# A change to a kernel

A Trainium2 kernel in Tile. Each change is traced through the code before it is run; then its result is given, and at the end why.

## The inputs

From the reference program:

~~~python
D_MODEL = 1024
BATCH = 1
SEQ = 1024
DEPTH = 2
GRID_W = 64
CTX_LEN = 256
EPS = 1e-6
N_MOD = 6
RET_HEADS = 4
RET_DK = 128
RET_DV = 128
RET_CHUNK = 128
ROPE_BASE = 10000.0
FNET_GROUPS = 4
FNET_CH = 128
DN_HEADS = 4
DN_DK = 128
DN_DV = 128
DN_CHUNK = 64
DN_CONV = 3
SGU_GROUPS = 4
SGU_CH = 128
SGU_CHUNK = 128
MOE_GROUPS = 4
MOE_EXP_PER_GROUP = 8
MOE_EXPERTS = MOE_GROUPS * MOE_EXP_PER_GROUP
MOE_TOP_K = 2
MOE_HIDDEN = 512
MOE_BLOCK = 128
RET_QK = RET_HEADS * RET_DK
RET_V = RET_HEADS * RET_DV
FNET_W = FNET_GROUPS * FNET_CH
E_K = RET_QK
E_V = 2 * RET_QK
E_G = 2 * RET_QK + RET_V
E_F = 2 * RET_QK + 2 * RET_V
EVEN_IN = E_F + FNET_W
EVEN_MIX = RET_V + FNET_W
DN_QK = DN_HEADS * DN_DK
DN_V = DN_HEADS * DN_DV
SGU_W = SGU_GROUPS * SGU_CH
O_K = DN_QK
O_V = 2 * DN_QK
O_Z = 2 * DN_QK + DN_V
O_A = O_Z + DN_V
O_U = O_A + 4 * DN_HEADS
O_S = O_U + SGU_W
ODD_IN = O_S + SGU_W
ODD_MIX = DN_V + SGU_W
kernel_name = 'hybrid_prefix_diffusion_block'
F32 = jnp.float32
~~~

The reference program's inputs, by name, type and shape:

~~~text
x: float32 [1, 1024, 1024]
c: float32 [1, 1024]
ctx: float32 [1, 256, 1024]
c_ctx: float32 [1024]
norm1_w: float32 [2, 1024]
norm2_w: float32 [2, 1024]
ada_w: float32 [2, 1024, 6144]
ada_b: float32 [2, 6144]
even_w_in: float32 [1, 1024, 2560]
ret_decay_logit: float32 [1, 2, 4]
ret_gn_w: float32 [1, 512]
even_w_out: float32 [1, 1024, 1024]
odd_w_in: float32 [1, 1024, 3088]
dn_conv_w: float32 [1, 3, 1536]
dn_a_log: float32 [1, 2, 4]
dn_dt_bias: float32 [1, 2, 4]
dn_norm_w: float32 [1, 128]
sgu_w: float32 [1, 4, 128, 128]
sgu_b: float32 [1, 4, 128]
odd_w_out: float32 [1, 1024, 1024]
router_g_w: float32 [2, 1024, 4]
router_g_b: float32 [2, 4]
router_e_w: float32 [2, 1024, 32]
router_e_b: float32 [2, 32]
moe_w_gate: float32 [2, 32, 1024, 512]
moe_w_up: float32 [2, 32, 1024, 512]
moe_w_down: float32 [2, 32, 512, 1024]
final_norm_w: float32 [1024]
~~~

## The kernel

This version passes the check below. Parts that the changes do not touch are left out, as marked.

~~~python
import math
from contextlib import ExitStack
import numpy as np
import concourse.bass as bass
import concourse.tile as tile
from concourse import mybir
F32 = mybir.dt.float32
F32R = mybir.dt.float32r
BF16 = mybir.dt.bfloat16
F16 = mybir.dt.float16
I32 = mybir.dt.int32
AF = mybir.ActivationFunctionType
OP = mybir.AluOpType
# ... lines 14 to 16 left out
P = 128
D = 1024
KD = D // P
NCTX = 256
NLAT = 1024
NTOK = NCTX + NLAT
EPS = 1e-6
BLKS = [(0, 256), (256, 512), (768, 512)]
ORDER1 = [5, 6, 4, 7, 3, 8, 2, 9]
CHAIN0, CHAIN = 1, 3.2
LEAD = 5
# ... lines 28 to 84 left out
class Ordered:
    def __init__(self, emit, nc):
        self.tensor, self.vector, self.scalar = [InOrder(emit, e) for e in (nc.tensor, nc.vector, nc.scalar)]
        self.gpsimd, self.sync = nc.gpsimd, nc.sync
class Emit:
# ... lines 90 to 92 left out
    def copy_act(self, out, in_, scale=1.0):
        self.nc.scalar.activation(out, in_, AF.Copy, scale=scale)
    def rsqrt(self, pool, x, n, name, scale=1.0, eps=EPS, fill=iter(())):
        v = self.nc.vector
        xe = pool.tile([P, n], F32, name=name + "_x", tag=name + "_x")
        xh = pool.tile([P, n], F32, name=name + "_h", tag=name + "_h")
        y = pool.tile([P, n], F32, name=name + "_y", tag=name + "_y")
        s = pool.tile([P, n], F32, name=name + "_s", tag=name + "_s")
        si = pool.tile([P, n], I32, name=name + "_i", tag=name + "_i")
        v.tensor_scalar(out=xe, in0=x, scalar1=scale, scalar2=eps, op0=OP.mult, op1=OP.add)
        v.tensor_scalar(out=xh, in0=xe, scalar1=-0.5, scalar2=None, op0=OP.mult)
        v.tensor_scalar(out=si, in0=xe.bitcast(I32), scalar1=1, scalar2=None, op0=OP.logical_shift_right)
        v.tensor_scalar(out=y.bitcast(I32), in0=si, scalar1=-1.0, scalar2=float(0x5F3759DF), op0=OP.mult, op1=OP.add)
        next(fill, 0)
        for _ in range(3):
            v.tensor_tensor(out=s, in0=y, in1=y, op=OP.mult)
            next(fill, 0)
            v.tensor_tensor(out=s, in0=s, in1=xh, op=OP.mult)
            next(fill, 0)
            v.scalar_tensor_tensor(out=y, in0=s, scalar=1.5, in1=y, op0=OP.add, op1=OP.mult)
            next(fill, 0)
        return y
    def after(self, inst, other):
        self.tc.add_manual_dep(inst.ins, other.ins.name, mybir.DependencyInfo(mybir.DependencyClass.NoSync, mybir.DependencyReason.DATA), reason="order")
    def split(self, pool, raw, shape, name, after=None):
        hi = pool.tile(shape, F32R, name=name + "h", tag=name + "h")
        lo = pool.tile(shape, F32R, name=name + "l", tag=name + "l")
        a = self.nc.scalar.activation(hi, raw, AF.Copy)
        b = self.nc.vector.tensor_tensor(out=lo, in0=raw, in1=hi.bitcast(F32), op=OP.subtract)
# ... lines 122 to 127 left out
        m(ps, lhsT=lh, rhs=rh, start=start, stop=False)
        m(ps, lhsT=lh, rhs=rl, start=False, stop=False)
        m(ps, lhsT=ll, rhs=rh, start=False, stop=stop)
    def run(self, upto=99):
        tc, nc = self.tc, self.nc
        with ExitStack() as st:
# ... lines 134 to 138 left out
            self.xs = [self.t["ctx"][0, 0:128], self.t["ctx"][0, 128:256]] + [self.t["x"][0, i * 128:(i + 1) * 128] for i in range(8)]
            self.rawn = 2112
            self.tags = {"op": ("op", 2), "lg": ("lg", 1)}
            with tc.tile_pool(name="raw", bufs=4, reuse_waits="tile") as self.raw:
# ... lines 143 to 153 left out
            self.raw = self.wring
            self.layer1()
            self.moe(1, 2)
            self.wst.close()
# ... lines 158 to 187 left out
    def ada_steps(self, layer, blk, pool, ps):
        nc, t = self.nc, self.t
        box = {}
        def step(k):
            w = self.raw.tile([P, self.rawn], F32, name="raw", tag="raw")[:, 0:2048]
# ... lines 193 to 225 left out
    def bcast(self, pool, src, name, bufs=None):
        r = pool.tile([P, D], F32, name=name, tag=name, bufs=bufs)
        self.nc.sync.dma_start(r, src.to_broadcast([P, D]))
        return r
    def mod_row(self, layer, which, i):
        return self.mods[layer][which:which + 1, i * D:(i + 1) * D]
    def mod_scale(self, pool, layer, w, which, i, name):
        a = self.bcast(pool, self.mod_row(layer, which, i), name)
# ... lines 234 to 238 left out
    def transpose_in(self, ps, x, xt):
        nc = self.nc
        for half in range(2):
# ... lines 242 to 244 left out
            nc.scalar.activation(xt[:, half * 4:half * 4 + 4, :], tp, AF.Copy)
    def norm_T(self, wk, ps, x):
        nc = self.nc
        junk = wk.tile([P, D], BF16, name="junk", tag="junk", bufs=1)
        ss = wk.tile([P, 1], F32, name="ss", tag="ss", bufs=2)
        nc.scalar.activation(junk, x, AF.Square, accum_out=ss)
        r = self.rsqrt(wk, ss, 1, "nr", scale=1.0 / D)
# ... lines 252 to 255 left out
    def modulate(self, layer, i, hT, xt):
# ... lines 257 to 259 left out
        hi, lo = [h[:, :, o:o + P] for h in hT[b]]
# ... lines 261 to 263 left out
        nc.scalar.activation(hi, xt, AF.Copy)
# ... lines 265 to 268 left out
    def wpiece(self, pool, W, c0, n=2):
        nc = self.nc
        raw = self.raw.tile([P, self.rawn], F32, name="raw", tag="raw")[:, 0:KD * n * P].rearrange("p (k c) -> p k c", k=KD)
        nc.sync.dma_start(raw, W[:, c0:c0 + n * P].rearrange("(k p) c -> p k c", p=P))
        for m in range(n):
            yield self.split(pool, raw[:, :, m * P:(m + 1) * P], [P, KD, P], "w")
    def layer0_a(self):
# ... lines 276 to 284 left out
        with ExitStack() as st:
            self.hst = ExitStack()
            h01 = pool(self.hst, name="hT", bufs=1)
            self.ada_begin(pool(st, name="ada", bufs=1))
            h2 = pool(st, name="hT2", bufs=1)
            hT = [tuple((h2 if b == 2 else h01).tile([P, KD, n], F32R, name=f"hT{x}{b}") for x in "hl") for b, (t0, n) in enumerate(BLKS)]
            f = lambda a: a.rearrange("p k n -> p (k n)").rearrange("p (i k n) -> p i k n", k=4, n=512)
            h0, h1 = [[f(x) for x in hT[b]] for b in range(2)]
            self.wo_at = {1: [x[:, 0] for x in h0], 0: [x[:, 0] for x in h1], 3: [x[:, 1] for x in h1]}
            wsp = pool(st, name="w", bufs=3)
            sg = pool(st, name="sg", bufs=2)
            ps = pool(st, name="ips", bufs=1, space=PSUM)
            bg = []
            with ExitStack() as s2:
                wk = pool(s2, name="nx", bufs=1)
                wv = pool(s2, name="wv", bufs=1)
                def xload(i):
                    x = wk.tile([P, D], F32, name="x", tag="x", bufs=4)
                    nc.sync.dma_start(x, self.xs[i])
# ... lines 304 to 306 left out
                def wv_half(h):
                    raw = self.raw.tile([P, self.rawn], F32, name="raw", tag="raw")[:, 0:2048].rearrange("p (k c) -> p k c", k=KD)
                    nc.sync.dma_start(raw, W[:, 1024 + h * 256:1280 + h * 256].rearrange("(k p) c -> p k c", p=P))
                    c = slice(h * 256, h * 256 + 256)
                    nc.scalar.activation(wvh[:, :, c], raw, AF.Copy)
                    nc.vector.tensor_tensor(out=wvl[:, :, c], in0=raw, in1=wvh[:, :, c].bitcast(F32), op=OP.subtract)
                xt = {}
                for i, f in enumerate(self.ada_steps(0, 0, sg, ps)):
# ... lines 315 to 319 left out
                self.modulate(0, 0, hT, xt.pop(0))
                wv_half(1)
                xt[2] = self.norm_T(wk, ps, xload(2))
                self.modulate(0, 1, hT, xt.pop(1))
                for blk in ((0, 1), (0, 2), (1, 0), (1, 1), (1, 2)):
                    bg += self.ada_steps(*blk, sg, ps)
                for i in range(10):
                    if i + 3 < 10:
                        xt[i + 3] = self.norm_T(wk, ps, xload(i + 3))
                    if i + 2 < 10:
                        self.modulate(0, i + 2, hT, xt.pop(i + 2))
                    b, o = self.place(i)
                    acc = ps.tile([P, 512], F32, name="acc", tag="acc", bufs=4)
                    for c in (slice(0, 256), slice(256, 512)) if i == 0 else (slice(0, 512),):
                        for k in range(KD):
                            self.mm3(acc[:, c], hT[b][0][:, k, o:o + P], hT[b][1][:, k, o:o + P], wvh[:, k, c], wvl[:, k, c], k == 0, k == KD - 1)
                    e = sg.tile([P, 512], F32, name="e", tag="e")
                    nc.scalar.activation(e, acc, AF.Copy)
                    nc.gpsimd.dma_start(self.v_d[i * P:(i + 1) * P, :], e)
                    if i >= 5:
                        bg.pop(0)()
            self.inproj0(st, hT, W, wsp, sg, ps, bg, pool)
    def inproj0(self, st, hT, W, wsp, sg, ps, bg, pool):
        tc, nc, t = self.tc, self.nc, self.t
        rp = pool(st, name="rp", bufs=1)
        fst = ExitStack()
# ... lines 346 to 355 left out
        seq = [(w, ch) for w in "fgkq" for ch in range(4)]
        for g in range(4):
            ch_todo.setdefault(g + 1, []).append(lambda g=g: ch_todo.setdefault(g + 2, []).insert(0, self.fnet(g, ft[g], fp, ps, chcs, tok, tokc)))
# ... lines 359 to 361 left out
        units = [(s, b) for s in range(14) for b in range(3)] + [(s, b) for b in range(3) for s in (14, 15)]
        w = {}
        for u, (s, b) in enumerate(units):
            what, ch = seq[s]
            t0, n = BLKS[b]
            if b == 0:
                if what == "k" and ch == 0:
                    fst.close()
                    rope = rp.tile([P, 2, NLAT], F32, name="rope", tag="tab")
                    nc.sync.dma_start(rope[:, 0, :], t["k_rope_c"])
                    nc.sync.dma_start(rope[:, 1, :], t["k_rope_s"])
                if what == "q" and ch == 0:
                    ret = self.ret_begin(ps)
                if ch % 2 == 0:
                    pieces = self.wpiece(wsp, W, cols[what] + ch * P)
                w[s] = next(pieces)
                if what == "f":
                    ft[ch] = fp.tile([P, NTOK], F32, name="ft", tag="ft")
            wh, wl = w[s]
            acc = ps.tile([P, 512], F32, name="acc", tag="acc", bufs=4)
            for k in range(KD):
                self.mm3(acc[:, 0:n], wh[:, k, :], wl[:, k, :], hT[b][0][:, k, :], hT[b][1][:, k, :], k == 0, k == KD - 1)
            if what == "f":
                nc.scalar.activation(ft[ch][:, t0:t0 + n], acc[:, 0:n], AF.Copy)
            else:
                self.evac0(what, ch, b, t0, n, acc, sg, rope)
            if bg and (b or s % 2):
                bg.pop(0)()
            if ret:
                ret.pop(0)()
            if s == 15 and b < 2:
                self.wo.update(self.load_wout(None, t["even_w_out"][0], self.wsc, [(1,), (0, 3)][b], self.wo_at))
            if b == 2:
                for f in ch_todo.pop(s, []):
# ... lines 396 to 398 left out
    def evac0(self, what, ch, b, t0, n, acc, sg, rope):
        nc = self.nc
        e = sg.tile([P, 512], F32, name="e", tag="e")
        dst = {"q": self.qT_d, "k": self.kT_d, "g": self.gT_d}[what]
        if what in "qk" and b > 0:
            l0 = t0 - NCTX
            a = sg.tile([P, 512], F32, name="ra", tag="ra", bufs=1)
# ... lines 406 to 409 left out
        else:
            nc.scalar.activation(e[:, 0:n], acc[:, 0:n], AF.Silu if what == "g" else AF.Copy)
        nc.gpsimd.dma_start(dst[ch * P:(ch + 1) * P, t0:t0 + n], e[:, 0:n])
    def fnet(self, g, ft, fp, ps, chcs, tok, tokc):
# ... lines 414 to 419 left out
        for c2 in range(5):
# ... lines 421 to 423 left out
            nc.scalar.activation(ac if c2 == 0 else X[:, 2 * c2 - 2:2 * c2, :], p, AF.Copy)
# ... lines 425 to 460 left out
        def tokens():
            yT = fp.tile([P, 8, 256], F32, name="fx", tag="fx").rearrange("p a b -> p (a b)")[:, 0:NTOK]
            for q in range(3):
# ... lines 464 to 473 left out
                nc.scalar.activation(o, p[:, 0:n, :], AF.Copy)
            nc.gpsimd.dma_start(self.yT_d[g * P:(g + 1) * P, :], yT)
        return tokens
    def decay_tables(self, pool, tmp):
# ... lines 478 to 481 left out
        nc.scalar.activation(lg, lg, AF.Exp, scale=-1.0)
        nc.scalar.activation(lg, lg, AF.Ln, bias=1.0)
        v.tensor_scalar(out=lg, in0=lg, scalar1=-1.0, scalar2=None, op0=OP.mult)
        pk = tmp.tile([P, D], F32, name="dtab")
# ... lines 486 to 493 left out
        nc.scalar.activation(self.gch, lg, AF.Exp, scale=128.0)
        E = tmp.tile([P, 2, 4, P], F32, name="dtab2")
        for d in range(2):
            v.tensor_scalar(out=self.wfb[:, 4 * d:4 * d + 4], in0=lg[:, 4 * d:4 * d + 4], scalar1=pos[:, d:d + 1], scalar2=None, op0=OP.mult)
            for h in range(4):
                nc.scalar.activation(self.rowd[:, d, h], row1[:, d * P:(d + 1) * P], AF.Exp, scale=lg[:, 4 * d + h:4 * d + h + 1])
                nc.scalar.activation(E[:, d, h], dist, AF.Exp, scale=lg[:, 4 * d + h:4 * d + h + 1])
# ... lines 501 to 505 left out
    def ret_begin(self, ps):
        tc, nc = self.tc, self.nc
        self.b0 = ExitStack()
        b0 = self.b0.enter_context(tc.tile_pool(name="b0", bufs=1, side="right", reuse_waits="tile"))
        self.SB_d = self.dr.tile([10, P, 512], F32, name="SB_d")
        with tc.tile_pool(name="dtp", bufs=1, side="right", reuse_waits="tile") as tmp:
            self.decay_tables(b0, tmp)
        wk = self.wk0 = self.b0.enter_context(tc.tile_pool(name="wk0", bufs=2, side="right", reuse_waits="tile"))
        order = [1, 0] + list(range(9, 1, -1))
        st = [None]
        def step(j):
            n, nn = order[j], order[j + 1]
# ... lines 518 to 546 left out
    def layer0_b(self):
        tc, nc, t = self.tc, self.nc, self.t
        pool = lambda s, **k: s.enter_context(tc.tile_pool(reuse_waits="tile", **k))
        with ExitStack() as st:
# ... lines 551 to 555 left out
            for s in range(12):
# ... lines 557 to 561 left out
                if 0 < s < 11:
                    o[s - 1] = self.outproj(0, wk, ps, s - 1, *m.pop(s - 1), wo)
                if s > 1:
                    self.router(0, wk, ps, s - 2, *o.pop(s - 2))
                    if s - 2 in (2, 5, 7, 9):
                        self.route_part(ps, *{2: (0, 3, "kv"), 5: (3, 3, "kv"), 7: (6, 2, "kv"), 9: (8, 2, "sc")}[s - 2])
        self.b0.close()
        self.hst.close()
    def load_wout(self, pool, W, scales, qs=(1, 0, 3, 2), at={}):
        nc = self.nc
        wo = {}
        for q in qs:
            nh, kh = divmod(q, 2)
            raw = self.raw.tile([P, self.rawn], F32, name="raw", tag="raw")[:, 0:2048].rearrange("p (k c) -> p k c", k=4)
            nc.sync.dma_start(raw, W[kh * 512:(kh + 1) * 512, nh * 512:(nh + 1) * 512].rearrange("(k p) c -> p k c", p=P))
            hi, lo = at.get(q) or [pool.tile([P, 4, 512], F32R, name=f"wo{x}{q}") for x in "hl"]
            if scales[kh * 4] is None:
                nc.scalar.activation(hi, raw, AF.Copy)
                nc.vector.tensor_tensor(out=lo, in0=raw, in1=hi.bitcast(F32), op=OP.subtract)
            else:
                for k in range(4):
                    s = scales[kh * 4 + k]
                    nc.scalar.activation(hi[:, k], raw[:, k], AF.Copy, scale=s)
                    nc.vector.scalar_tensor_tensor(out=lo[:, k], in0=raw[:, k], scalar=s, in1=hi[:, k].bitcast(F32), op0=OP.mult, op1=OP.subtract)
            wo[nh, kh] = (hi, lo)
        return wo
    def mid_setup(self, layer, b1):
        nc, t = self.nc, self.t
        self.modp = b1
        self.x1_d = self.dr.tile([NTOK, D], F32, name=f"x1_d{layer}")
        self.h2_t0 = 2 * layer
        self.h2_d = self.dr.tile([NTOK - 2 * layer * P, D], F32, name=f"h2_d{layer}")
        self.wr = b1.tile([P, KD, 36], F32, name="wr")
        nc.sync.dma_start(self.wr[:, :, 0:4], t["router_g_w"][layer].rearrange("(k p) c -> p k c", p=P))
        nc.sync.dma_start(self.wr[:, :, 4:36], t["router_e_w"][layer].rearrange("(k p) c -> p k c", p=P))
# ... lines 597 to 601 left out
    def ret_chunk(self, wk, ps, n):
# ... lines 603 to 633 left out
        r = self.rsqrt(wk, mv[:, :, 1], 4, "gn")
# ... lines 635 to 642 left out
    def mix_split(self, wk, a, b):
# ... lines 644 to 646 left out
        for j, src in ((4, b), (0, a)):
            nc.scalar.activation(mh[:, j:j + 4], src, AF.Copy)
            nc.vector.tensor_tensor(out=ml[:, j:j + 4], in0=src, in1=mh[:, j:j + 4].bitcast(F32), op=OP.subtract)
        return mh, ml
    def outproj(self, layer, wk, ps, n, mh, ml, wo):
# ... lines 652 to 654 left out
        if self.modset != which:
            self.modset = which
            b1 = self.modp
            self.g1 = self.bcast(b1, self.mod_row(layer, which, 2), "g1")
            self.S2 = self.bcast(b1, self.mod_row(layer, which, 3), "S2")
            n2w = self.bcast(wk, self.t["norm2_w"][layer:layer + 1, :], "h2", bufs=1)
            self.A2 = self.mod_scale(b1, layer, n2w, which, 4, "A2")
        x = wk.tile([P, D], F32, name="x", tag="x", bufs=3)
        nc.sync.dma_start(x, self.xs[n])
        ss = wk.tile([P, 1], F32, name="ss", tag="ss")
# ... lines 665 to 674 left out
        h2 = wk.tile([P, D], F32, name="h2", tag="h2", bufs=1)
        nc.scalar.activation(h2, x, AF.Square, accum_out=ss)
        r = self.rsqrt(wk, ss, 1, "n2", scale=1.0 / D)
# ... lines 678 to 682 left out
    def router(self, layer, wk, ps, i, x, r, which):
        nc = self.nc
        v = nc.vector
        if self.rset != which:
            self.rset = which
            self.wra, self.rk = self.wr, self.rb
# ... lines 689 to 691 left out
            for k in range(KD):
                nc.tensor.matmul(lg, lhsT=self.S2c[:, layer, which, k:k + 1].to_broadcast([P, P]), rhs=self.wr[:, k, :], start=(k == 0), stop=(k == KD - 1))
            v.tensor_tensor(out=self.rk, in0=lg, in1=self.rb, op=OP.add)
            v.tensor_tensor(out=self.wra, in0=self.wr, in1=self.A2c[:, layer, which, :, None].to_broadcast([P, KD, 36]), op=OP.mult)
        xT = wk.tile([P, KD, P], F32, name="h2T", tag="h2T", bufs=1)
        for half in range(2):
# ... lines 698 to 700 left out
            nc.scalar.activation(xT[:, half * 4:half * 4 + 4], tp, AF.Copy)
# ... lines 702 to 705 left out
    def chunk_T(self, pool, src, n, tag, bufs=None):
# ... lines 707 to 709 left out
    def flat(self, pool, src, tag, bufs=None):
# ... lines 711 to 727 left out
    def route_part(self, ps, a, n, tag):
# ... lines 729 to 734 left out
        scr = self.raw.tile([P, self.rawn], F32, name="raw", tag="raw")
        at = [0]
        def sm(*sh):
            m = int(np.prod(sh))
            x = scr[:, at[0]:at[0] + m]
            at[0] += m
            assert at[0] <= self.rawn
# ... lines 742 to 770 left out
        for o in (o1, o2):
            f = sm(n, 4, 8)
            tt(out=f, in0=bc(og[:, :, :, None], n, 4, 8), in1=bc(o[:, :, None, :], n, 4, 8), op=OP.mult)
            oh.append(f.rearrange("p n g e -> p n (g e)"))
# ... lines 775 to 794 left out
        Bs = [sm(P) for _ in range(2 if n == 1 else 3)]
# ... lines 796 to 813 left out
        d, sg, e2, w1 = sm(n, 4), sm(n), sm(n), sm(n)
# ... lines 815 to 818 left out
        red(out=sg, in_=d, op=OP.add, axis=AX.X)
        v.reciprocal(sg, sg)
        ts(out=w1, in0=e2, scalar1=1.0, scalar2=None, op0=OP.add)
        v.reciprocal(w1, w1)
        tt(out=self.tokg[:, tl, 0, 1], in0=w1, in1=sg, op=OP.mult)
# ... lines 824 to 831 left out
    def route_end(self, wk, xp, ps):
# ... lines 833 to 858 left out
        ge = wk.tile([P, D], F32, name="ge", tag="ye", bufs=self.ny)[:, 0:640].rearrange("p (a b) -> p a b", a=20)
# ... lines 860 to 902 left out
    def moe(self, layer, t0, tail=None):
# ... lines 904 to 909 left out
        self.y2_d = self.dr.tile([2 * NR, D], F32, name=f"y2_d{layer}")
        with ExitStack() as st:
# ... lines 912 to 921 left out
            for i in range(NX):
                xe.append(xp.tile([P, D], F32, name=f"xe{i}"))
                nc.gpsimd.memset(xe[i], 0.0)
            nw = [0]
            def load(src):
# ... lines 927 to 929 left out
                elif nw[0] % 3:
                    w = self.raw.tile([P, self.rawn], F32, name="raw", tag="raw")[:, 0:2048]
# ... lines 932 to 946 left out
            def parts(w):
                for k in range(0, 4, 2):
                    hi, lo = self.split(ms, w[:, k:k + 2], [P, 2, 512], "mw", head.pop() if head else None)
                    for j in range(2):
                        yield k + j, hi[:, j], lo[:, j]
            def rows_T(x):
                xh = wk.tile([P, KD, P], F32R, name="xTh", tag="xTh")
                xl = wk.tile([P, KD, P], F32R, name="xTl", tag="xTl")
                for h in range(2):
# ... lines 956 to 958 left out
                    nc.scalar.activation(xh[:, h * 4:h * 4 + 4], tp, AF.Copy)
                    v.tensor_tensor(out=xl[:, h * 4:h * 4 + 4], in0=tp, in1=xh[:, h * 4:h * 4 + 4].bitcast(F32), op=OP.subtract)
                return xh, xl
            def gate_up(xT, w):
                acc = []
                for i, nm in enumerate("gu"):
# ... lines 965 to 969 left out
                    acc.append(a)
# ... lines 971 to 976 left out
            def act_T(a):
                tp = ps.tile([P, 4, P], F32, name="at", tag="tp", bufs=2)
# ... lines 979 to 981 left out
            def down(aT, w, gate):
                y = wk.tile([P, D], F32, name="ye", tag="ye", bufs=NY)
                for h in range(2):
# ... lines 985 to 987 left out
                    self.moe_act = nc.scalar.activation(y[:, h * 512:(h + 1) * 512], acc, AF.Copy, scale=gate)
# ... lines 989 to 991 left out
            def ahead(n):
                while todo and len(have) < n:
                    have.append(load(todo.pop(0)))
            def first(e):
                ahead(10)
                w = [have.pop(0) for _ in range(6)]
# ... lines 998 to 1009 left out
            for e in range(32):
                nxt = first(e + 1) if e < 31 else None
                if e > 0:
                    next(over, 0)
# ... lines 1014 to 1020 left out
    def moe_rest(self, wk, xp, xe, load, halves, gather, scatter, rows_T, gate_up, act, act_T, down):
# ... lines 1022 to 1025 left out
        def block(x, j, si, gate, ahead=None):
# ... lines 1027 to 1031 left out
            scatter(down(act_T(a), w[4:], gate), si)
        gather(xe[0], self.ogi[:, 0:1])
        with ExitStack() as st:
# ... lines 1035 to 1049 left out
    def layer1_pre(self):
        self.wst = ExitStack()
        self.wring = self.wst.enter_context(self.tc.tile_pool(name="wring", bufs=4, side="right", reuse_waits="tile"))
    def layer1_ws(self):
# ... lines 1054 to 1056 left out
        for cols in ([(2576, 264)], [(2840, 248), (2048, 16)]):
            raw = self.raw.tile([P, 2112], F32, name="raw", tag="raw")
            r3 = raw.rearrange("p (k c) -> p k c", k=KD)
# ... lines 1060 to 1063 left out
            hi, lo = [self.wring.tile([P, 2112], F32R, name="wr" + x, tag="raw") for x in "hl"]
            self.after(nc.scalar.activation(hi, raw, AF.Copy), self.moe_act)
            nc.vector.tensor_tensor(out=lo, in0=raw, in1=hi.bitcast(F32), op=OP.subtract)
            self.ws.append([w.rearrange("p (k c) -> p k c", k=KD) for w in (hi, lo)])
    def layer1(self):
# ... lines 1069 to 1071 left out
        self.x2_d = dr.tile([NTOK, D], F32, name="x2_d")
        self.xs = [self.x2_d[i * P:(i + 1) * P, :] for i in range(10)]
# ... lines 1074 to 1083 left out
        self.U_d = dr.tile([20, P, 512], F32, name="U_d")
        pool = lambda s, **k: s.enter_context(tc.tile_pool(reuse_waits="tile", **k))
        self.tags = {"op": ("acc", 2), "lg": ("x", 3)}
        with ExitStack() as s1:
            h12 = pool(s1, name="hU", bufs=1)
            h0st, ckst = ExitStack(), ExitStack()
            h0 = pool(h0st, name="hU0", bufs=1, side="right")
            hT = [tuple((h12 if b else h0).tile([P, KD, n], F32R, name=f"hU{x}{b}") for x in "hl") for b, (t0, n) in enumerate(BLKS)]
            f = lambda a, i: a.rearrange("p k n -> p (k n)").rearrange("p (i k n) -> p i k n", k=4, n=512)[:, i]
            wo_at = {q: [f(x, q % 2) for x in hT[1 if q < 2 else 2]] for q in range(4)}
            ps = pool(s1, name="ips1", bufs=1, space=PSUM)
            with ExitStack() as st:
                raw = pool(st, name="raw1", bufs=2)
                cp = pool(st, name="cp1", bufs=1)
# ... lines 1098 to 1132 stand in the diff
            self.wo.update(self.load_wout(None, t["odd_w_out"][0], self.wsc, (3, 2), wo_at))
            hh = {}
            for i in range(10):
                if 0 < i < 8:
                    while self.steps < 7 + i // 2:
                        next(self.chain)
                    for _ in self.dn_out(self.co, ps, i):
                        pass
                if 0 < i < 9:
                    hh[i - 1] = self.outproj(1, wk, ps, ORDER1[i - 1], *self.mm.pop(i - 1), self.wo)
                if i > 1:
                    self.router(1, wk, ps, i - 2, *hh.pop(i - 2))
                    if i - 2 in (2, 5, 7):
                        self.route_part(ps, *{2: (0, 3, "c0"), 5: (3, 3, "c0"), 7: (6, 2, "c0")}[i - 2])
            ckst.close()
    def delta_chain(self, ck, ps):
        S = [ck.tile([P, 4, P], F32, name=f"S{d}", bufs=1) for d in range(2)]
        self.OF = {}
        o0, o1 = list(range(10)), [1, 0] + list(range(9, 1, -1))
        for j in range(10):
            self.steps = j
            gens = [self.dn_chunk(ck, ps, o[j], d, S[d], j) for d, o in enumerate((o0, o1))]
            while gens:
                gens = [g for g in gens if next(g, 0) is None]
                if gens:
# ... lines 1158 to 1163 stand in the diff
        y = [wk.tile([P, D], F32, name=f"y{k}", tag=f"y{k}", bufs=(6, 3)[k]) for k in range(2)]
# ... lines 1165 to 1179 stand in the diff
            nc.gpsimd.dma_start(self.x2_d[r0:r0 + P, :], y[0])
        return y[0]
    def norm_in(self, ps, i, xn, hT):
        nc = self.nc
        w = 1 if i < 2 else 0
        b, o = self.place(i)
        hi, lo = [h[:, :, o:o + P] for h in hT[b]]
        xt = xn.rearrange("p (k c) -> p k c", k=KD)
        for half in range(2):
            tp = ps.tile([P, 4, P], F32, name="tp", tag="tp", bufs=2)
            for k in range(4):
                nc.tensor.transpose(tp[:, k, :], xn[:, (half * 4 + k) * P:(half * 4 + k + 1) * P], self.ident)
            for k in range(4):
                q = half * 4 + k
                nc.scalar.activation(xt[:, q], tp[:, k], AF.Identity, scale=self.Ac[:, 1, w, q:q + 1], bias=self.Sc[:, 1, w, q:q + 1])
# ... lines 1195 to 1200 stand in the diff
        b, o = self.place(i)
# ... lines 1202 to 1207 stand in the diff
            nc.scalar.activation(ac, acc[0:16, 0:256], AF.Copy)
            tp = ps.tile([P, 2, 16], F32, name="tp", tag="tp", bufs=2)
            for j in range(2):
                self.nc.tensor.transpose(tp[:, j, :], ac[:, j * P:(j + 1) * P], self.ident[0:16, 0:16])
            v.tensor_copy(self.abt[:, 0:2, :], tp)
        if i < 2:
            return
        s = sg.tile([P, 512], F32, name="s", tag="e")
        for half, w in enumerate(self.ws):
            acc = ps.tile([P, 512], F32, name="acc", tag="acc", bufs=2)
            for k in range(KD):
                self.mm3(acc[:, 0:264], hT[b][0][:, k, o:o + P], hT[b][1][:, k, o:o + P], w[0][:, k, :], w[1][:, k, :], k == 0, k == KD - 1)
            n = 264 if half == 0 else 248
            nc.scalar.activation(s[:, half * 264:half * 264 + n], acc[:, 0:n], AF.Gelu)
            if half:
                v.tensor_copy(self.abt[:, i, :], acc[:, 248:264])
            else:
                yield
        nc.gpsimd.dma_start(self.s_d[i * P:(i + 1) * P, :], s)
        s6 = sg.tile([P, 4, 6], F32, name="s6", tag="s6")
        yield
        for g in range(4):
            v.bn_stats(out=s6[:, g, :], in_=s[:, g * P:(g + 1) * P])
            yield
        for g in range(4):
            v.bn_aggr(out=self.smv[:, i - 2, g, :], in_=s6[:, g, :])
            yield
    def sgu(self, sg, ps, i, wsT, sb):
        nc = self.nc
        v = nc.vector
        s = self.flat(sg, self.s_d[i * P:(i + 1) * P, :], "e")
        for _ in range(5):
            yield
        for g in range(4):
            v.tensor_scalar(out=s[:, g, :], in0=s[:, g, :], scalar1=self.smv[:, i - 2, g, 0:1], scalar2=self.smv[:, i - 2, g, 1:2], op0=OP.subtract, op1=OP.mult)
        yield
        tp = ps.tile([P, 4, P], F32, name="tp", tag="tp", bufs=2)
        for g in range(4):
            self.nc.tensor.matmul(tp[:, g, :], lhsT=s[:, g, :], rhs=wsT[:, g, :], start=True, stop=True)
        v.tensor_tensor(out=s, in0=tp, in1=sb, op=OP.add)
# ... lines 1248 to 1254 stand in the diff
        cw = cp.tile([P, 12, 3], F32, name="cw")
        for j in range(3):
            nc.sync.dma_start(cw[:, :, j], t["dn_conv_w"][0, j:j + 1, :].rearrange("a (b p) -> p (a b)", p=P))
        pst, gst = ExitStack(), ExitStack()
# ... lines 1259 to 1270 stand in the diff
        def beat():
            now[0] += 1
            for x in list(live):
                n = now[0] - x[2]
                if int(n / x[1]) > int((n - 1) / x[1]) and next(x[0], 0) == 0:
                    live.remove(x)
        def gates():
            yield from self.gate_weights(sg, ps, wsT)
            yield from self.dn_gates(gp, ps)
            var = gp.tile([P, 32], F32, name="var")
            v.tensor_copy(var.rearrange("p (i g) -> p i g", g=4), self.smv[:, :, :, 1])
            r = self.rsqrt(gp, var, 32, "sr")
            v.tensor_copy(self.smv[:, :, :, 1], r.rearrange("p (i g) -> p i g", g=4))
            yield from self.dn_decay(dp, order)
        def preps():
            g = [self.dn_prep(pp, ps, n, 8 if i else 2) for i, n in enumerate(order)]
            k = 0
            while g:
                for x in [x for i, x in enumerate(g[:3]) if k >= 11 * (i + 10 - len(g)) - (6 if i + 10 - len(g) else 0)]:
                    if next(x, 0) == 0:
                        g.remove(x)
                k += 1
                yield
        def sgus():
            for n in ORDER1:
                yield from self.sgu(sg, ps, n, wsT, sb)
        def piece(s):
# ... lines 1298 to 1306 stand in the diff
                v.tensor_tensor(out=w[s][:, 1, k:k + 4], in0=r[:, k:k + 4], in1=w[s][:, 0, k:k + 4].bitcast(F32), op=OP.subtract)
# ... lines 1308 to 1325 stand in the diff
                pp = self.sp = pool(pst, name="pp1", bufs=1)
                self.dn_prep_begin(pp, sg)
                prep = preps()
                live.insert(0, (prep, 1, now[0]))
            if (what, ch, b) == ("q", 0, 1):
                h0st.close()
                ck = pool(ckst, name="ck", bufs=2, side="right")
                self.chain = self.delta_chain(ck, ps)
            if (what, ch, b) == ("z", CHAIN0, 1):
                for _ in prep:
                    pass
                pst.close()
                self.ofp = pool(ckst, name="of", bufs=1, side="right")
                self.co = pool(ckst, name="co", bufs=1, side="right")
# ... lines 1340 to 1343 left out
            for k in range(KD):
                self.mm3(acc[:, 0:n], w[s][:, 0, k, :], w[s][:, 1, k, :], hT[b][0][:, k, :], hT[b][1][:, k, :], k == 0, k == KD - 1)
                if k in ((2, 5, 7) if b == 0 else (1, 2, 3, 5, 6, 7)):
                    beat()
            if conv is None:
                e = sg.tile([P, 512], F32, name="e", tag="e")
                nc.scalar.activation(e, acc, AF.Silu if what == "z" else AF.Gelu)
                nc.gpsimd.dma_start((self.zT_d if what == "z" else self.uT_d)[ch * P:(ch + 1) * P, t0:t0 + n], e)
            else:
                start(self.conv1(sg, ps, what, ch, b, n, conv, cw, acc))
            if s == 19:
                self.wo.update(self.load_wout(None, t["odd_w_out"][0], self.wsc, [(1,), (0,)][b - 1], wo_at))
            if s == 18 and b == 2:
                first = self.dn_out(self.co, ps, 0)
                next(first)
        self.nc = tc.nc
        next(first, 0)
    def conv1(self, sg, ps, what, ch, b, n, conv, cw, acc):
        nc = self.nc
# ... lines 1363 to 1372 stand in the diff
            return
        yield
        y = sg.tile([P, NLAT], F32, name="cy", tag="cy")[:, 0:L]
        c = conv + ch
        nc.scalar.activation(y, xr[:, 1:L + 1], AF.Copy, scale=cw[:, c, 1:2])
        yield
        v.scalar_tensor_tensor(out=y, in0=xr[:, 0:L], scalar=cw[:, c, 0:1], in1=y, op0=OP.mult, op1=OP.add)
        yield
        v.scalar_tensor_tensor(out=y, in0=xr[:, 2:L + 2], scalar=cw[:, c, 2:3], in1=y, op0=OP.mult, op1=OP.add)
        yield
        nc.scalar.activation(y, y, AF.Silu)
        for _ in range(3 if what == "v" else 1):
            yield
        g0 = 0 if b == 0 else NCTX
        if what == "v":
            yt = y.rearrange("p (m c) -> p m c", c=P)
            for j in range(0, L // P, 4):
                m = min(4, L // P - j)
# ... lines 1391 to 1393 left out
                nc.scalar.activation(yt[:, j:j + m], tp[:, 0:m], AF.Copy)
                yield
            nc.gpsimd.dma_start(self.v_d[g0:g0 + L, ch * P:(ch + 1) * P].rearrange("(m p) c -> p m c", p=P), yt)
            return
        nc.gpsimd.dma_start((self.kT_d if what == "k" else self.qT_d)[ch * P:(ch + 1) * P, g0:g0 + L], y)
        nc.scalar.activation(xr[:, 0:L], y, AF.Square)
        for _ in range(6 if what == "k" else 3):
            yield
        p = ps.tile([P, 8], F32, name="qn", tag="tp", bufs=2)
        for m in range(L // P):
            nc.tensor.matmul(p[:, m:m + 1], lhsT=xr[:, m * P:(m + 1) * P], rhs=self.one, start=True, stop=True)
        s = self.rq if what == "q" else self.rk1
        n0 = 0 if what == "q" else g0 // P
        v.tensor_copy(s[:, n0:n0 + L // P, ch], p[:, 0:L // P])
        if ch == 3:
            yield
            f = s[:, n0:n0 + L // P].rearrange("p m h -> p (m h)")
            v.tensor_copy(f, self.rsqrt(self.sp, f, L // 32, f"qr{b}"))
    def gate_weights(self, sg, ps, wsT):
        nc = self.nc
        wsr = sg.tile([P, 4, P], F32, name="e", tag="e")
# ... lines 1415 to 1422 left out
        nc.scalar.activation(wsT, tp, AF.Copy)
    def dn_gates(self, gp, ps):
# ... lines 1425 to 1427 left out
        al = gp.tile([P, 8], F32, name="al")
        dt = gp.tile([P, 8], F32, name="dtb")
        nc.sync.dma_start(al, t["dn_a_log"].rearrange("a d h -> a (d h)").to_broadcast([P, 8]))
        nc.sync.dma_start(dt, t["dn_dt_bias"].rearrange("a d h -> a (d h)").to_broadcast([P, 8]))
        tri = gp.tile([P, 3, P], F32, name="tri3")
# ... lines 1433 to 1435 left out
        self.far = gp.tile([P, 2, P], F32, name="far")
        nc.sync.dma_start(self.far, t["k_far"].rearrange("p (d c) -> p d c", d=2))
        def T(name, pool=gp):
# ... lines 1439 to 1446 left out
        nc.scalar.activation(u, u, AF.Exp, scale=-1.0)
        nc.scalar.activation(self.beta, self.abt[:, :, 8:16], AF.Exp, scale=-1.0)
# ... lines 1449 to 1454 left out
        for _ in range(6):
# ... lines 1456 to 1470 left out
        rw = gp.tile([80, P], F32, name="rw_")
# ... lines 1472 to 1474 left out
    def dn_decay(self, dp, order):
        nc = self.nc
        todo, done = [], []
        for i in range(12):
            if i < 10:
                n = order[i]
                g = dp.tile([P, 8, P], F32, name="dec", tag="dec")
                src = self.row_d[n * 8:n * 8 + 8, :].rearrange("(a r) c -> a (r c)", a=1)
                nc.sync.dma_start(g.rearrange("p h c -> p (h c)"), src.to_broadcast([P, 1024]))
                todo.append((n, g))
            if i > 1:
                n, g = x = todo.pop(0)
                done.append(x)
# ... lines 1488 to 1500 left out
    def dn_prep_begin(self, pp, sg):
        v = self.nc.vector
        lf = sg.tile([P, 1024], F32, name="lvf", tag="cy")
# ... lines 1504 to 1513 left out
    def dn_prep(self, pp, ps, n, lead):
# ... lines 1515 to 1520 left out
        for d in range(2):
            AT[d] = self.flat(pp, self.E_d[2 * n + d], "E1", bufs=2)
            nc.gpsimd.tensor_tensor(out=AT[d], in0=AT[d], in1=b4(self.beta[:, n, 4 * d:4 * d + 4]), op=OP.mult)
            nc.gpsimd.affine_select(out=AT[d], in_=AT[d], pattern=[[0, 4], [1, P]], base=0, channel_multiplier=-1, compare_op=OP.not_equal, fill=0.0)
        for _ in range(lead):
# ... lines 1526 to 1535 left out
        nc.scalar.activation(kx[:, 0], tp, AF.Copy)
# ... lines 1537 to 1542 left out
        for d in range(2):
            A[d], Al[d], T[d], U[d] = [pp.tile([P, 4, P], F16, name=f"{x}16{d}", tag=f"{x}16{d}", bufs=2) for x in ("A", "L", "T", "U")]
            v.tensor_tensor(out=AT[d], in0=kk, in1=AT[d], op=OP.mult)
            nc.scalar.activation(T[d], AT[d], AF.Copy, scale=4096.0)
# ... lines 1547 to 1554 left out
        for d in range(2):
# ... lines 1556 to 1558 left out
            nc.scalar.activation(T[d], tq, AF.Copy)
        for l in range(1, 7):
# ... lines 1561 to 1570 left out
            for d in range(2):
# ... lines 1572 to 1578 left out
                nc.scalar.activation(self.half(T[d], l, d), blk(tu[:, 0]), AF.Copy)
                nc.scalar.activation(Uc, blk(tu[:, 1]), AF.Copy)
        yield
        Rh, Rl, Wd = {}, {}, {}
        for d in range(2):
# ... lines 1584 to 1589 left out
            nc.scalar.activation(Rh[d], p, AF.Copy, scale=-1.0)
            v.scalar_tensor_tensor(out=Rl[d], in0=p, scalar=-1.0, in1=Rh[d], op0=OP.mult, op1=OP.subtract)
        yield
        for d in range(2):
# ... lines 1594 to 1596 left out
            nc.scalar.activation(Wd[d], p, AF.Copy, scale=1.0 / 4096)
# ... lines 1598 to 1667 left out
    def dn_out(self, wk, ps, i):
# ... lines 1669 to 1678 left out
        ss, rho = [wk.tile([P, 4], F32, name=x, tag=x) for x in ("oss", "rho")]
        sq = wk.tile([P, 4, P], F32, name="sq", tag="sm", bufs=2)
        nc.scalar.activation(sq, o, AF.Square)
        v.tensor_reduce(out=ss, in_=sq, op=OP.add, axis=AX.X)
        sc = float(np.float32(128.0) ** np.float32(-0.5))
        v.tensor_scalar(out=rho, in0=self.rq[:, m, :], scalar1=sc, scalar2=None, op0=OP.mult)
        v.tensor_tensor(out=ss, in0=ss, in1=rho, op=OP.mult)
        v.tensor_tensor(out=ss, in0=ss, in1=rho, op=OP.mult)
        r = self.rsqrt(wk, ss, 4, "qr", scale=1.0 / 128)
# ... lines 1688 to 1695 left out
    def final_pre(self, tile):
        nc, t = self.nc, self.t
        self.fx = []
        for i in range(4):
            x = tile().rearrange("p (a d) -> p a d", a=2)
            for j in range(2):
                r0 = (2 * i + j + 2) * P
                nc.sync.dma_start(x[:, j], self.x1_d[r0:r0 + P, :])
                self.fx.append(x[:, j])
        x = tile().rearrange("p (a d) -> p a d", a=2)
        nc.sync.dma_start(x[:, 0], t["final_norm_w"].rearrange("(a d) -> a d", a=1).to_broadcast([P, D]))
        nc.sync.dma_start(x[:, 1], self.mod_row(1, 0, 5).to_broadcast([P, D]))
        self.fw, self.fG2 = x[:, 0], x[:, 1]
    def final(self, wk):
        nc = self.nc
        v = nc.vector
        for i, x in enumerate(self.fx):
            y = self.raw.tile([P, self.rawn], F32, name="raw", tag="raw")[:, 0:2048].rearrange("p (a d) -> p a d", a=2)
# ... lines 1714 to 1717 left out
            ss = wk.tile([P, 1], F32, name="ss", tag="ss")
            nc.scalar.activation(y[:, 0], x, AF.Square, accum_out=ss)
            r = self.rsqrt(wk, ss, 1, "nr", scale=1.0 / D)
# ... lines 1721 to 1725 left out
def kernel(**inputs):
# ... lines 1727 to 1738 left out
    out = nc.dram_tensor("out_0", (1, NLAT, D), F32, kind="ExternalOutput").ap()
# ... lines 1740 to 1743 left out
~~~

## The check

Each version is built for the chip and then run in the instruction-level simulator with its race detector on. The run must end, and the outputs must be finite and agree with the reference within bounds. A version can fail by a data race, a semaphore race, a deadlock, NaN or inf, wrong values, a read of memory that it has not written, or a refusal by the build. The simulator fills memory that was never written with NaN and refuses most reads of bytes that still belong to an earlier tile. Tile gives a tile its slot at its first write; tiles of one tag take their slots in the order in which the code first writes them, while other ready work may be reordered; a deadlock over slots is found when the kernel is built. The race detector takes semaphore waits and drains, with what follows from them, as order. Queue order serves between TensorE's matmuls and transposes, except in the row-tile case below; on another engine it does not order a compute instruction's write after an earlier compute instruction's read, whatever the distance. It also counts as data races, when nothing orders them, two engines on one PSUM bank and 32-partition quadrant, reads included; two matmuls from different row tiles of one tiling mode into one bank and quadrant; and two Pool instructions in which different Q7 cores both read or both write the same 16 partitions, the cores being counted from each operand's start partition. A wait on an engine's compute instruction covers its earlier compute instructions. Most reads of SBUF or PSUM bytes last written under another tensor's name are refused, padding included.

## Change 1, to the kernel above

~~~diff
--- before.py
+++ after.py
@@ -1098,35 +1098,9 @@
                 sg = pool(st, name="sg1", bufs=2)
                 self.abt = cp.tile([P, 10, 16], F32, name="abt")
                 self.smv = cp.tile([P, 8, 4, 2], F32, name="smv")
-                with ExitStack() as s2:
-                    wk = pool(s2, name="nx1", bufs=2)
-                    nc = self.nc = Ordered(self, nc)
-                    ld, xs = {}, {}
-                    bn = iter(())
-                    for i in range(-LEAD, 10):
-                        if i + LEAD < 10:
-                            ld[i + LEAD] = self.combine_load(wk, i + LEAD)
-                        gen = self.inproj_s(sg, ps, i, hT) if i >= 0 else iter(())
-                        if 0 <= i + 1 < 10:
-                            x, r = xs[i + 1]
-                            nc.scalar.activation(x, x, AF.Copy, scale=r)
-                        if 0 <= i + 3 < 10:
-                            xs[i + 3] = self.combine(i + 3, *ld.pop(i + 3))
-                        if 0 <= i + 2 < 10:
-                            ss = wk.tile([P, 1], F32, name="ss", tag="ss", bufs=2)
-                            junk = wk.tile([P, D], BF16, name="junk", tag="junk", bufs=1)
-                            nc.scalar.activation(junk, xs[i + 2], AF.Square, accum_out=ss)
-                            xs[i + 2] = xs[i + 2], self.rsqrt(wk, ss, 1, "nr", scale=1.0 / D, fill=bn)
-                        for _ in bn:
-                            pass
-                        next(gen, 0)
-                        if 0 <= i + 1 < 10:
-                            self.norm_in(ps, i + 1, xs.pop(i + 1)[0], hT)
-                        next(gen, 0)
-                        bn = gen
-                    for _ in bn:
-                        pass
-                self.inproj1(hT, raw, cp, sg, ps, pool, h0st, ckst, wo_at)
+                s2 = ExitStack()
+                rest = self.boundary(pool(s2, name="nx1", bufs=2), sg, ps, hT)
+                self.inproj1(hT, raw, cp, sg, ps, pool, h0st, ckst, wo_at, rest, s2)
             b1 = pool(s1, name="c1", bufs=1)
             wk = pool(s1, name="cw", bufs=1)
             self.mid_setup(1, b1)
@@ -1158,6 +1132,44 @@
                     yield
             self.steps = j + 1
             yield
+    def boundary(self, wk, sg, ps, hT):
+        nc = self.nc = Ordered(self, self.tc.nc)
+        at = list(range(2, 10)) + [0, 1]
+        ld, xs = {}, {}
+        bn = iter(())
+        for i in range(-LEAD, 10):
+            if i + LEAD < 10:
+                ld[i + LEAD] = self.combine_load(wk, at[i + LEAD])
+            gen = self.inproj_s(sg, ps, at[i], hT) if i >= 0 else iter(())
+            if 0 <= i + 1 < 10:
+                x, r = xs[i + 1]
+                nc.scalar.activation(x, x, AF.Copy, scale=r)
+                if i >= 7:
+                    yield
+            if 3 <= i + 3 < 10:
+                xs[i + 3] = self.combine(at[i + 3], *ld.pop(i + 3))
+            if 0 <= i + 2 < 10:
+                ss = wk.tile([P, 1], F32, name="ss", tag="ss", bufs=2)
+                junk = wk.tile([P, D], BF16, name="junk", tag="junk", bufs=1)
+                nc.scalar.activation(junk, xs[i + 2], AF.Square, accum_out=ss)
+                xs[i + 2] = xs[i + 2], self.rsqrt(wk, ss, 1, "nr", scale=1.0 / D, fill=bn)
+            for _ in bn:
+                pass
+            if 0 <= i + 3 < 3:
+                xs[i + 3] = self.combine(at[i + 3], *ld.pop(i + 3))
+            next(gen, 0)
+            if 0 <= i + 1 < 10:
+                for _ in self.norm_in(ps, at[i + 1], xs.pop(i + 1)[0], hT):
+                    if i >= 7:
+                        yield
+            if i == 7:
+                yield i
+            next(gen, 0)
+            bn = gen
+            if i >= 7:
+                yield
+        for _ in bn:
+            yield
     def combine_load(self, wk, i):
         nc = self.nc
         r0 = i * P
@@ -1165,15 +1177,17 @@
         x = wk.tile([P, D], F32, name="x", tag="x", bufs=3)
         for k in range(2):
             nc.sync.dma_start(y[k], self.y2_d[2 * r0:2 * r0 + 2 * P, :].rearrange("(p k) d -> p k d", k=2)[:, k])
+        if i == 2:
+            self.G2 = self.bcast(wk, self.mod_row(0, 0, 5), "G2", bufs=1)
         nc.sync.dma_start(x, self.x1_d[r0:r0 + P, :])
-        if i in (0, 2):
-            self.G2 = self.bcast(wk, self.mod_row(0, 1 if i < 2 else 0, 5), "G2", bufs=1)
+        if i == 0:
+            self.G2 = self.bcast(wk, self.mod_row(0, 1, 5), "G2", bufs=1)
         return x, y, self.G2
     def combine(self, i, x, y, G2):
         nc = self.nc
         v = nc.vector
         r0 = i * P
-        (v if i == 0 else nc.gpsimd).tensor_tensor(out=y[0], in0=y[0], in1=y[1], op=OP.add)
+        (v if i == 2 else nc.gpsimd).tensor_tensor(out=y[0], in0=y[0], in1=y[1], op=OP.add)
         v.tensor_tensor(out=y[0], in0=y[0], in1=G2, op=OP.mult)
         v.tensor_tensor(out=y[0], in0=x, in1=y[0], op=OP.add)
         if i >= 2:
@@ -1195,6 +1209,7 @@
             s = slice(half * 4, half * 4 + 4)
             nc.scalar.activation(hi[:, s], xt[:, s], AF.Copy)
             nc.vector.tensor_tensor(out=lo[:, s], in0=xt[:, s], in1=hi[:, s].bitcast(F32), op=OP.subtract)
+            yield
     def inproj_s(self, sg, ps, i, hT):
         nc = self.nc
         v = nc.vector
@@ -1202,6 +1217,7 @@
         if i == 1:
             acc = ps.tile([P, 512], F32, name="acc", tag="acc", bufs=2)
             w = self.ws[1]
+            yield
             for k in range(KD):
                 self.mm3(acc[0:16, 0:256], w[0][:, k, 248:264], w[1][:, k, 248:264], hT[0][0][:, k, :], hT[0][1][:, k, :], k == 0, k == KD - 1)
             ac = sg.tile([16, 256], F32, name="ac", tag="e")
@@ -1248,7 +1264,7 @@
         nc.gpsimd.dma_start(self.gsT_d.rearrange("(g p) t -> p g t", p=P)[:, :, i * P:(i + 1) * P], s)
         yield
         yield
-    def inproj1(self, hT, raw, cp, sg, ps, pool, h0st, ckst, wo_at):
+    def inproj1(self, hT, raw, cp, sg, ps, pool, h0st, ckst, wo_at, rest, s2):
         tc, nc, t = self.tc, self.nc, self.t
         v = nc.vector
         W = t["odd_w_in"][0]
@@ -1259,12 +1275,10 @@
         nw = self.cst.tile([P, 1], F32, name="dnw")
         nc.sync.dma_start(nw, t["dn_norm_w"].rearrange("a p -> p a"))
         self.wo, self.wsc, self.mm = {}, [nw] * 4 + [None] * 4, {}
-        gp = self.sp = pool(gst, name="gp", bufs=1)
-        dp = pool(gst, name="dp", bufs=6)
         wsT = cp.tile([P, 4, P], F32, name="wsT")
         sb = cp.tile([P, 4, P], F32, name="sb")
         nc.sync.dma_start(sb, t["sgu_b"].rearrange("a g p -> a (g p)").to_broadcast([P, 512]).rearrange("q (g p) -> q g p", g=4))
-        order = (0, 1, 9, 2, 8, 3, 7, 4, 6, 5)
+        order = (9, 2, 8, 3, 7, 4, 6, 5, 1, 0)
         now, live = [0], []
         def start(g, every=1):
             live.append((g, every, now[0]))
@@ -1298,9 +1312,9 @@
             c0 = (512, 1024, 0, 1536, 2064)[s // 4] + s % 4 * P
             r = raw.tile([P, KD, P], F32, name="raw1", tag="raw1")
             nc.sync.dma_start(r, W[:, c0:c0 + P].rearrange("(k p) c -> p k c", p=P))
-            w[s] = self.wring.tile([P, 2112], F32R, name="wr", tag="raw")[:, 0:2048].rearrange("p (s k c) -> p s k c", s=2, k=KD)
             for _ in range(4):
                 yield
+            w[s] = self.wring.tile([P, 2112], F32R, name="wr", tag="raw")[:, 0:2048].rearrange("p (s k c) -> p s k c", s=2, k=KD)
             nc.scalar.activation(w[s][:, 0], r, AF.Copy)
             yield
             for k in (0, 4):
@@ -1308,18 +1322,32 @@
                 yield
         w = {}
         names = [(what, ch) for what in "kvqzu" for ch in range(4)]
-        units = [(s, b) for s in range(18) for b in range(3) if b or s < 8] + [(s, b) for b in (1, 2) for s in (18, 19)]
-        for s in range(2):
-            for _ in piece(s):
+        units = [(s, b) for s in range(18) for b in (1, 2, 0) if b or s < 8] + [(s, b) for b in (1, 2) for s in (18, 19)]
+        two = [piece(s) for s in range(2)]
+        for x in two:
+            next(x)
+        next(rest)
+        for x in two:
+            for _ in x:
                 pass
-        gate = gates()
-        start(gate)
+        next(rest)
+        live.append((rest, 1, 0))
+        seen = 2
         for s, b in units:
-            if s + 2 not in w and s + 2 < 20:
-                start(piece(s + 2))
+            if (s, b) == (0, 0):
+                for _ in rest:
+                    pass
+                s2.close()
+                gp = self.sp = pool(gst, name="gp", bufs=1)
+                dp = pool(gst, name="dp", bufs=6)
+                gate = gates()
+                start(gate)
+            if s + 2 == seen < 20 and (s or not b):
+                start(piece(seen))
+                seen += 1
             what, ch = names[s]
             conv = {"k": 4, "v": 8, "q": 0}.get(what)
-            if (what, ch, b) == ("v", 0, 0):
+            if (what, ch, b) == ("v", 0, 1):
                 for _ in gate:
                     pass
                 gst.close()
@@ -1363,10 +1391,13 @@
         v = nc.vector
         L = NCTX if b == 0 else NLAT
         if b < 2:
-            self.xr = sg.tile([P, NLAT + 2], F32, name="xr", tag="xr")
-            v.memset(self.xr[:, 0:1], 0.0)
-            v.memset(self.xr[:, L + 1:L + 2], 0.0)
-        xr = self.xr
+            xr = sg.tile([P, NLAT + 2], F32, name="xr", tag="xr") if b else sg.tile([P, 512], F32, name="xr0", tag="e")
+            v.memset(xr[:, 0:1], 0.0)
+            v.memset(xr[:, L + 1:L + 2], 0.0)
+        if b == 1:
+            self.xr = xr
+        elif b == 2:
+            xr = self.xr
         o = 1 + (512 if b == 2 else 0)
         nc.scalar.activation(xr[:, o:o + n], acc[:, 0:n], AF.Copy)
         if b == 1:
~~~

### Trace

1. The hunks in order.
- layer1: the boundary loop becomes the generator `boundary`, with pool nx1 held by `s2`; `inproj1` receives `rest` and `s2`.
- `boundary`: token order `at = [2..9, 0, 1]`, with yields from i = 7; the first three combines follow the bn drain.
- `combine_load` and `combine`: G2 (bufs=1) is loaded for the latent tokens first, then at token 0.
- `norm_in` yields per half; `inproj_s` yields before the ctx matmuls.
- `inproj1`: gp and dp open later; `order = (9, 2, 8, 3, 7, 4, 6, 5, 1, 0)`; units run b = 1, 2, 0; piece starts move.
- `conv1`: the b = 0 row buffer moves from tag xr to tag "e" of sg1 (2 slots).

2. Boundary indices. Load j is emitted at i = j-5, combine j at j-3, its square at j-2, its norm at j-1. Tag x holds j = i+3..i+5, three tiles against bufs=3. Tag y0 holds j = i+1..i+5, five against 6. These fit.

3. G2. The second G2 is loaded with token 0 (j = 8) at i = 3, while token 9 (j = 7) reads the first G2 in `combine` at i = 4. Does the single slot form a cycle? Token 9's own loads were emitted at i = 2. Its combine uses gpsimd and vector and does not need the new G2. `self.sync` is the plain queue in `Ordered`, so the G2 DMA can wait alone. Closed.

4. wring has 4 slots, filled by the hi and lo tiles of ws[0] and ws[1]. The first `next(rest)` stops at i = 7, after the scaling activation and before the last latent `next(gen, 0)`. Pieces 0 and 1 are then drained and write w[0] and w[1], which need the slots of ws[0]. The last reader of ws[0] is emitted by the second `next(rest)`: half 0 of token 9. Is there a cycle? Those matmuls need hT of token 9, normalized at i = 6, and an acc bank whose gelu was already emitted. The pieces put nothing on TensorE. The matmuls can therefore run, ws[0] is released, and the pieces follow. Closed.

5. In `inproj1`, `tc, nc, t = self.tc, self.nc, self.t` runs before the generator body sets `self.nc = Ordered(...)`. `nc` there is thus the plain object, and the pieces and z/u evacuations lose their forced order. Tile still tracks their data dependences, and fewer order edges add no cycle.

6. acc banks (2) while `rest` is live. Beats of unit (0,1): 1 finishes half 1 of the norm of token 0, 2 reaches `yield i`, 3 emits half 1 of token 9, 4 scales token 1, 5 drains the bn work and emits norm half 0, 6 emits half 1. At beat 3 the new acc takes the bank of half 0, whose gelu is already emitted. Unit (0,2), beat 1: `rest` only finishes i = 8, then conv1 of (0,1) copies its acc and returns. Beat 2: the ctx matmuls take that freed bank, and the `ac` activation follows the copy in ACT order. No cycle. Beat 3 ends `rest`, so the drain at (0,0) is empty and `s2.close()` precedes gp.

7. Tag "e". The ctx row buffer xr0 lives about 12 beats for k. Between two b = 0 units lie 15 beats, so two xr0 do not overlap. `gate_weights` takes its tile at the first beat of (0,0), before the first xr0 is written. The start of `sgus` is left out, so its overlap with xr0 cannot be decided; no printed line shows a third live tile.

8. `self.xr`. b = 1 sets it at the first beat of the b = 2 unit; b = 2 reads it at the first beat of the following unit, ahead of the next b = 1. The ctx path has its own `xr`. Correct.

9. `delta_chain` consumes chunks 0 and 1 first, while the preps now end with them. The preps are drained at `("z", CHAIN0, 1)`. The start of the chain is left out, but the printed lines at "q" only create the generator.

10. First prep against the k convolution. Prep order now begins with chunk 9, with lead 2: `self.dn_prep(pp, ps, n, 8 if i else 2)`. Are chunk 9's k values written by then? The (k,3,2) conv holds them. It starts after unit (k,3,2), and (k,3,0) has only three beats, `(2, 5, 7) if b == 0`. When (v,0,1) begins, conv1 has made three steps: the copy, the ACT multiply, and the first `scalar_tensor_tensor`.
Its next steps: 4 the second `scalar_tensor_tensor`, 5 Silu, 6 the kT_d DMA and Square, then six yields; 12 writes `rk1`; 13 runs the rsqrt.

11. At (v,0,1), `live.insert(0, (prep, 1, now[0]))` puts prep ahead of the conv. Beat 1: prep step 1, conv step 4. Beat 2: prep step 2, conv step 5. Beat 3: prep passes its two lead yields, and only afterwards does conv step 6 emit the kT_d write. The `rk1` column for head 3 comes at beat 9, its rsqrt at beat 10.
Before the change the first chunk was 0, and (k,3,0) was followed by 6 + 6 beats, so conv had made 12 steps: kT_d and `rk1` were written and the rsqrt came on beat 1. Chunk 9 then began at k = 16. Lead 2 was therefore sound for chunk 0; for chunk 9 the margin is gone.

12. Does prep read kT_d that early? The loading line lies in 1515 to 1520 or 1526 to 1535, both left out. k reaches prep only through kT_d, since y is a temporary of tag cy. The printed E_d load stands before the lead, whose apparent purpose is to cover loads; the transposed k goes into `kx[:, 0]` soon after it. A load in either place without a further yield precedes the write in code order. Tile orders by traced accesses, so a read traced before the write is not made to wait for it: rows 384 to 511, columns 1152 to 1279 would be unwritten, or stale from layer 0 if the DRAM tile is shared. The allocation is left out too. `rk1` for head 3 would likewise be unwritten if used before beat 9.

13. The second prep, chunk 2, starts at k = 5 (beat 6), after the kT_d write, and its lead of 8 carries it past the rsqrt. Only chunk 9 is exposed.

14. Weighing: slots, banks, G2 and the weight ring hold. The one strong fault is chunk 9's prep running ahead of head 3's latent k and its norm. It is not a race, since a traced write after a read is ordered; the wrong contents are consumed. Unwritten bytes are NaN; stale layer 0 data would instead give wrong values. The forecast is NaN on the way, with doubt because the reading line is unseen.

Verdict before the run: it produces NaN or inf (chance of passing: 27 in 100).

### Result

The version produced NaN or inf.

~~~text
NonfiniteError: kT1_d_12436 has 16384 nan elements, 25%
~~~

## Trying a fix

Steps 10 to 12 found this. In `kT1_d`, 16384 elements are one head's 128 x 128 block, a quarter of a four-head chunk: head 3, chunk 9. `order` beginning with 9 set it off. Yields in `preps` cover a load on either side of the lead; a longer lead might not.

~~~diff
--- before.py
+++ after.py
@@ -1298,4 +1298,6 @@
             yield from self.dn_decay(dp, order)
         def preps():
+            for _ in range(10):
+                yield
             g = [self.dn_prep(pp, ps, n, 8 if i else 2) for i, n in enumerate(order)]
             k = 0
~~~

Ten yields put chunk 9's first step on beat 11. The `kT_d` write of (k,3,2) is emitted on beat 3, `rk1` on beat 9 and its rsqrt on beat 10, so both are traced first. Spacing between chunks stays; the drain at ("z", CHAIN0, 1) takes up the later end. No space is added. The shifted phase against `conv1` on tag tp, or a hidden fault in left-out lines, remains a moderate risk. Chance of passing: 82 in 100.

The patched version passed the check.

The pass confirms that holding every prep back ten beats is enough. The delay cures the fault: the same load is now emitted after its store, and the change's order and overlap of `rest` stay. Given up are ten beats of prep beside the v convolutions. The store alone asks for at most three, fewer if the left-out load stands after the lead; the others cover `rk1`, whose need no run tested. The patched version was not run on a chip.

## Why change 1 failed

Tile does not make a load wait for a store that the code emits later, so only the count of beats orders chunk 9's load after the last latent k store. The rule comes from how Tile traces accesses in program order.

The base kernel, with the same lead of 2, started with chunk 0, whose conv had had 12 beats, and reached chunk 9 at k = 16. A chip would consume whatever those DRAM bytes hold, so it is harmed too.

The trace in hindsight. Steps 10 to 12 decided it, and their counts hold: three beats in (k,3,0), 12 before chunk 0 in the base kernel, k = 16 for the third prep.

Step 12 rested on the left-out loading line and DRAM allocation. The message settles both doubts: k was read too early, and the block had not been written yet, rather than being stale from layer 0. Use of `rk1` before beat 9 stays unproved; the failing run stopped at `kT1_d`, and the patched version moves the first prep past that write as well. Step 7 left the start of `sgus` open; the patched version passed with that start unchanged.

To carry over. When a change reorders units or chunks in a kernel that paces generators by beats, recount the beats from each producer's DRAM store to the first consumer's load; here the last head and the new first chunk had the least margin.
